# A change to a kernel

A Trainium2 kernel in raw Bass. Each change is traced through the code before it is run; then its result is given, and at the end why.

## The inputs

From the reference program:

~~~python
D_MODEL = 1024
BATCH = 1
SEQ = 256
DEPTH = 2
GRID_W = 64
CTX_LEN = 256
HEAD_DIM = 64
Q_BLOCK = 128
ROPE_BASE = 10000.0
EPS = 1e-6
NEG_INF = -1e30
N_MOD = 9
FFN_RES = 0.5
D_FF = 2816
MLA_HEADS = 8
MLA_Q_RANK = 256
MLA_KV_RANK = 128
MLA_NOPE = 64
MLA_ROPE = 32
MLA_V = 64
GQA_HEADS = 8
GQA_KV_HEADS = 2
SWA_HEADS = 8
SWA_KV_HEADS = 2
WINDOW = 128
NA_HEADS = 8
NA_ROWS = 8
NA_COLS = 16
N_AB = (DEPTH + 1) // 2
N_CD = DEPTH // 2
AB_IN = MLA_Q_RANK + MLA_KV_RANK + MLA_ROPE + (GQA_HEADS + 2 * GQA_KV_HEADS) * HEAD_DIM
AB_OUT = MLA_HEADS * MLA_V + GQA_HEADS * HEAD_DIM
CD_IN = (SWA_HEADS + 2 * SWA_KV_HEADS) * HEAD_DIM + 3 * NA_HEADS * HEAD_DIM
CD_OUT = (SWA_HEADS + NA_HEADS) * HEAD_DIM
kernel_name = 'hybrid_mla_gqa_swa_na_macaron_dit'
_drawn_inputs = setup_inputs
def setup_inputs(seed: int = 0) -> dict:
    key = jax.random.key(seed)
    ks = jax.random.split(key, 24)
    f32 = jnp.float32
    def nrm(k, shape, fan_in, s=1.0):
        return jax.random.normal(k, shape, f32) * (s * fan_in ** -0.5)
    def gain(k, shape):
        return 1.0 + 0.1 * jax.random.normal(k, shape, f32)
    return {
        'x': jax.random.normal(ks[0], (BATCH, SEQ, D_MODEL), f32),
        'c': jax.random.normal(ks[1], (BATCH, D_MODEL), f32),
        'ctx': jax.random.normal(ks[2], (BATCH, CTX_LEN, D_MODEL), f32),
        'c_ctx': jax.random.normal(ks[3], (D_MODEL,), f32),
        'ada_w': nrm(ks[4], (DEPTH, D_MODEL, N_MOD * D_MODEL), D_MODEL, 0.5),
        'ada_b': 0.02 * jax.random.normal(ks[5], (DEPTH, N_MOD * D_MODEL), f32),
        'norm_g': gain(ks[6], (DEPTH, 6, D_MODEL)),
        'ffn_w_gate': nrm(ks[7], (DEPTH, 2, D_MODEL, D_FF), D_MODEL),
        'ffn_w_up': nrm(ks[8], (DEPTH, 2, D_MODEL, D_FF), D_MODEL),
        'ffn_w_down': nrm(ks[9], (DEPTH, 2, D_FF, D_MODEL), D_FF),
        'ab_w_in': nrm(ks[10], (N_AB, D_MODEL, AB_IN), D_MODEL),
        'mla_q_norm': gain(ks[11], (N_AB, MLA_Q_RANK)),
        'mla_w_uq': nrm(ks[12], (N_AB, MLA_Q_RANK, MLA_HEADS * (MLA_NOPE + MLA_ROPE)), MLA_Q_RANK),
        'mla_kv_norm': gain(ks[13], (N_AB, MLA_KV_RANK)),
        'mla_w_ukv': nrm(ks[14], (N_AB, MLA_KV_RANK, MLA_HEADS * (MLA_NOPE + MLA_V)), MLA_KV_RANK),
        'gqa_q_norm': gain(ks[15], (N_AB, HEAD_DIM)),
        'gqa_k_norm': gain(ks[16], (N_AB, HEAD_DIM)),
        'ab_w_out': nrm(ks[17], (N_AB, AB_OUT, D_MODEL), AB_OUT),
        'cd_w_in': nrm(ks[18], (N_CD, D_MODEL, CD_IN), D_MODEL),
        'swa_sink': jax.random.normal(ks[19], (N_CD, SWA_HEADS), f32),
        'na_rpb': 0.1 * jax.random.normal(ks[20], (N_CD, NA_HEADS, 2 * NA_ROWS - 1, 2 * NA_COLS - 1), f32),
        'cd_w_out': nrm(ks[21], (N_CD, CD_OUT, D_MODEL), CD_OUT),
    }
def setup_inputs(seed=0):
    import zlib
    import numpy as np
    out = dict(_drawn_inputs(seed))
    spreads = {}
    factors = {'mla_q_norm': 5.154,
     'gqa_q_norm': 7.663,
     'gqa_k_norm': 5.726,
     'swa_sink': 8.0,
     'na_rpb': 8.0}
    for name, (base, spread) in spreads.items():
        noise = np.random.default_rng([zlib.crc32(name.encode()), seed]).standard_normal(out[name].shape)
        drawn = base * np.exp(spread * noise) if base else spread * noise
        out[name] = jnp.asarray(drawn.astype(out[name].dtype))
    for name, factor in factors.items():
        out[name] = (out[name] * factor).astype(out[name].dtype)
    return out
~~~

## The kernel

This version passes the check below. Parts that the changes do not touch are left out, as marked.

~~~python
import concourse.bass as bass
from concourse import mybir
from contextlib import ExitStack
import numpy as np
F32 = mybir.dt.float32
F32R = mybir.dt.float32r
ALU = mybir.AluOpType
ACT = mybir.ActivationFunctionType
AX_X = mybir.AxisListType.X
P = 128
D = 1024
KD = D // P
LAT = 256
CTX = 256
NT = LAT + CTX
DFF = 2816
NF = DFF // P
LAYERS = 2
EPS = 1e-6
UW = 2048
UF = UW // KD
GU_STEPS = DFF // UF
DOWN_UNITS = NF * D // UW
ADA_W = 512
ADA_CH = ADA_W // P
ADA_K = 2
ADA_PCS = KD // ADA_K
ADA_PRO = 4
ADA_ALL = LAYERS * 9 * D // ADA_W
ADA_FFN = 7
ADA_MIX = (15, 5)
DEEP = 3
POOL_CH = 6
HD = 64
QK = 96
MLA_SCALE = float(QK) ** -0.5
HD_SCALE = float(HD) ** -0.5
GRID = 64
NEG = -1e30
C_ADAB, C_NORM, C_C, C_CC, C_QN, C_KVN, C_GQ, C_GK = 0, 144, 240, 248, 256, 258, 259, 260
N_COLS = 264
K_ID, K_ONE, K_KEEP = 0, 128, 256
M_BLK, M_P64, M_P96, M_C64, M_S64, M_C96, M_S96, M_END0 = 0, 128, 256, 384, 640, 896, 1152, 1408
M_SWA, M_NA, M_END1 = 1408, 1920, 1984
# ... lines 45 to 59 left out
    def angles(rot):
        per_axis = rot // 2
        inv = np.float32(10000.0) ** (-np.arange(0, per_axis, 2, dtype=np.float32) / np.float32(per_axis))
        return np.concatenate([row[:, None] * inv, col[:, None] * inv], -1).astype(np.float32)
# ... lines 64 to 77 left out
    def __init__(self, names, base):
        self.value = {n: base + i + 1 for i, n in enumerate(names)}
        self.next = base
        self.end = base + len(names)
    def at(self, *name):
        return self.value[name]
    def did(self, sem, instruction, *name):
        self.next += 1
        assert self.value[name] == self.next, name
        instruction.then_inc(sem, 1)
# ... lines 88 to 131 left out
    waiting, flip = prep(1), None
# ... lines 133 to 162 left out
def pe_steps(t, layer):
    k = t[0]
    if k == "rank":
        return [("sum",) + t[1:]]
    if k == "norm":
        return [("sum",) + t[1:]]
    if k in ("proj", "rope", "score", "turn", "value"):
        return [t]
    return []
# ... lines 172 to 219 left out
def dit_kernel(nc, x, c, ctx_x, c_ctx, ada_w, ada_b, norm_g, ffn_w_gate, ffn_w_up, ffn_w_down,
# ... lines 221 to 223 left out
    with es:
        def sb(name, shape, dt=F32):
            return es.enter_context(nc.sbuf_tensor(name, shape, dt))
        def sem(name):
            return es.enter_context(nc.semaphore(name))
        X = sb("X", [P, KD, NT])
        raw = [sb(f"raw{s}", [P, UW]) for s in range(2)]
        wsp = [sb(f"wsp{s}", [P, 2, UW], F32R) for s in range(2)]
        with nc.sbuf_tensor("ada_raw", [P, 2, ADA_K, ADA_W], F32) as ada_raw:
            pass
        ada_lo = sb("ada_lo", [P, 2, ADA_K, ADA_W], F32R)
        with nc.sbuf_tensor("arow", [4, ADA_W], F32) as arow:
            pass
        ada_hi = sb("ada_hi", [P, ADA_K, ADA_W], F32R)
        T = [sb(f"T{i}", [P, NT]) for i in range(4)]
# ... lines 239 to 257 left out
        with nc.sbuf_tensor("Ysb", [P, KD, NT], F32) as Ysb:
            pass
        with nc.sbuf_tensor("h_whole", [P, KD, 2, NT], F32) as h_whole:
            pass
        H = sb("H", [P, KD, 2, NT], F32R)
        with nc.sbuf_tensor("ada_pro", [P, KD, ADA_PRO * ADA_W], F32) as ada_pro:
            pass
        with ExitStack() as pro:
            pro_lo = pro.enter_context(nc.sbuf_tensor("pro_lo", [P, KD, ADA_PRO * ADA_W], F32R))
            pro_hi = pro.enter_context(nc.sbuf_tensor("pro_hi", [P, KD, ADA_W], F32R))
        with ExitStack() as m0:
            def sm(name, shape, dt=F32):
                return m0.enter_context(nc.sbuf_tensor(name, shape, dt))
# ... lines 271 to 285 left out
        with ExitStack() as m1:
            def sm(name, shape, dt=F32):
                return m1.enter_context(nc.sbuf_tensor(name, shape, dt))
# ... lines 289 to 298 left out
        A = sb("A", [P, NF, 2, NT], F32R)
# ... lines 300 to 304 left out
        ps = [es.enter_context(nc.psum_tensor(f"ps{b}", [P, 512], F32)) for b in range(8)]
        rpb_win = nc.dram_tensor("rpb_win", (8, 7, GRID, 127), F32).ap()
# ... lines 307 to 310 left out
        w_in = [sem(f"w_in{s}") for s in range(2)]
        hi_ready = sem("hi_ready")
        lo_ready = sem("lo_ready")
# ... lines 314 to 338 left out
        y_done = sem("y_done")
# ... lines 340 to 357 left out
        mix_in = sem("mix_in")
        rq_ready = sem("rq_ready")
        mhalf_ready = sem("mhalf_ready")
        win_in = sem("win_in")
        toe_in = sem("toe_in")
        sink_in = sem("sink_in")
        toe_ready = sem("toe_ready")
        pe_step = sem("pe_step")
        act_step = sem("act_step")
        dve_step = sem("dve_step")
# ... lines 368 to 371 left out
        MIX_IN = (7, 9)
        base, phase = 0, []
# ... lines 374 to 379 left out
        def kview(ap, lo_, n):
            return ap.rearrange("(k p) n -> p k n", p=P)[:, :, lo_:lo_ + n]
# ... lines 382 to 388 left out
        def unit_width(n):
            for l in range(LAYERS):
                j = n - phase[3 * l + 1]
                if 0 <= j < MIX_IN[l]:
                    s = mix_src[l][j].shape
                    return s[1] * s[2]
            return UW
# ... lines 396 to 404 left out
        plans = []
# ... lines 406 to 413 left out
        unit_end = [
            {0: ("proj", "cq", 1), 1: ("proj", "kr", 0), 2: ("proj", "q", 7), 3: ("proj", "k", 7),
             4: ("proj", "bv", 0), 5: ("proj", "bq", 5), 6: ("proj", "bq", 7)},
            {0: ("proj", "cv", 0), 1: ("proj", "cq", 1), 2: ("proj", "dv", 1), 3: ("proj", "dv", 3),
             4: ("proj", "dk", 1), 5: ("proj", "cq", 3), 6: ("proj", "dk", 3), 7: ("proj", "dq", 5),
             8: ("proj", "dq", 7)},
        ]
        def work_order(l):
            o = []
            for t in plans[l][0]:
                if t[0] == "proj":
                    o.append((t, "dve", t))
                elif t[0] == "norm" and t[1] == "bq":
                    o.append((("sum",) + t[1:], "dve", ("squares",) + t[1:]))
                elif t[0] in ("rank", "norm"):
                    o.append((("sum",) + t[1:], "act", ("root",) + t[1:]))
                elif t[0] == "rope":
                    o.append((t, "dve", ("sin",) + t[1:]))
            return o
        work = [work_order(l) for l in range(LAYERS)]
        B_WORK, B_ADA, B_S, B_PT, B_O = (0, 1), 2, (3, 4, 5), 6, 7
        B_ADA_NORM = 6
        def work_bank(l, name):
            i = [u[0] for u in work[l]].index(name)
            return ps[B_WORK[i % len(B_WORK)]]
        NW_POST = (NT, NT, NT, NT, LAT, LAT)
        NW_PRE = (NT, NT, NT, NT, NT, LAT)
        def bank_of(ch):
            return (ch + 4) % 8
        PRO_BANKS = (4, 6, 7, 3)
        SUM_W = 64
        SS1, SS2 = 4, 5
        ada_cols = ada_w.rearrange("l (k p) n -> l p k n", p=P)
        def ada_landed(k):
            return ada_in[k % 2], 16 * (k // 2 + 1)
        ADA_SPLIT = ADA_FFN * ADA_PCS + 1
        def ada_load(eng, k):
            if k >= 2:
                eng.wait_ge(ada_mm, k - 1)
            l, c0 = divmod((ADA_PRO + k // ADA_PCS) * ADA_W, 9 * D)
            kk = ADA_K * (k % ADA_PCS)
            eng.dma_start(ada_raw[:, k % 2, :, :], ada_cols[l][:, kk:kk + ADA_K, c0:c0 + ADA_W]).then_inc(ada_landed(k)[0], 16)
        def x_landed(b, ch):
            if ch < POOL_CH:
                return x_ready, POOL_CH * b + ch + 1
            return xd_ready, (KD - POOL_CH) * b + ch - POOL_CH + 1
        def h_landed(r, ch):
            if ch < POOL_CH:
                return hl_ready, POOL_CH * r + ch + 1
            return hd_ready, (KD - POOL_CH) * r + ch - POOL_CH + 1
        def ada_blocks(m):
            return m // ADA_CH - ADA_PRO + 1
        def wviews(n, k):
            w = wsp[n % 2]
            width = unit_width(n)
            return [w[:, h, 0:width].rearrange("p (k n) -> p k n", k=k) for h in range(2)]
        block = es.enter_context(nc.Block())
        @block.sync
        def _(sp):
# ... lines 473 to 481 left out
            for r, g in ((3, gqa_q_norm), (4, gqa_k_norm)):
                for h in range(2):
                    sp.dma_start(rows[r:r + 1, 2, h * HD:(h + 1) * HD], g).then_inc(rows_in, 16)
            sp.dma_start(sinkc[:], swa_sink.broadcast_to([P, 8])).then_inc(sink_in, 16)
            xr = x[0].rearrange("(t p) n -> p t n", p=P)
            cr = ctx_x[0].rearrange("(t p) n -> p t n", p=P)
# ... lines 488 to 493 left out
            def free(n):
                sp.wait_ge(hi_ready, n - 1)
                sp.wait_ge(lo_ready, n - 1)
            def load(n, src, k):
                dst = raw[n % 2][:, 0:src.shape[1] * src.shape[2]].rearrange("p (k n) -> p k n", k=k)
                sp.dma_start(dst, src).then_inc(w_in[n % 2], 16)
            def ada_beside(r):
                for j in range(ADA_PCS):
                    if ada_norm[r] * ADA_PCS + j + 2 < (ADA_ALL - ADA_PRO) * ADA_PCS:
                        ada_load(sp, ada_norm[r] * ADA_PCS + j + 2)
            def ffn(n0, l, s):
# ... lines 505 to 507 left out
                if n0 == 0:
# ... lines 509 to 516 left out
                    with sp.Fori(0, ADA_FFN) as i:
                        for j in range(ADA_PCS):
                            sp.wait_ge(ada_mm, ADA_PCS * i + j + 1)
                            kk = ADA_K * ((2 + j) % ADA_PCS)
                            src = ada_cols[0][:, kk:kk + ADA_K, bass.ds((ADA_PRO + (2 + j) // ADA_PCS) * ADA_W + i * ADA_W, ADA_W)]
                            sp.dma_start(ada_raw[:, j % 2, :, :], src).then_inc(ada_in[j % 2], 16)
                            if j % 2 == 1:
                                part = j // 2
                                sp.wait_ge(hi_ready, 2 * i + part + 3)
                                sp.wait_ge(lo_ready, 2 * i + part + 3)
                                load(part, (gate, up)[part][:, :, bass.ds(i * UF + 2 * UF, UF)], KD)
                else:
# ... lines 529 to 532 left out
                with sp.Fori(ADA_FFN + 2 if n0 == 0 else 1, GU_STEPS) as i:
                    for j, w in enumerate((gate, up)):
                        sp.wait_ge(hi_ready, n0 + 2 * i + j - 1)
                        sp.wait_ge(lo_ready, n0 + 2 * i + j - 1)
                        load(n0 + j, w[:, :, bass.ds(i * UF, UF)], KD)
                n1 = n0 + 2 * GU_STEPS
                with sp.Fori(0, DOWN_UNITS // 2) as i:
                    for j in range(2):
                        sp.wait_ge(hi_ready, n1 + 2 * i + j - 1)
                        sp.wait_ge(lo_ready, n1 + 2 * i + j - 1)
                        load(n1 + j, down[:, bass.ds(4 * i + 2 * j, 2), :], 2)
                free(n1 + DOWN_UNITS - 1)
                load(n1 + DOWN_UNITS - 1, down[:, 2 * (DOWN_UNITS - 1):, :], 2)
            for l in range(LAYERS):
                ffn(phase[3 * l], l, 0)
                mc = (mc0, mc1)[l]
                n0 = phase[3 * l + 1]
                def mixer_unit(j):
                    free(n0 + j)
                    if j < MIX_IN[l]:
                        load(n0 + j, mix_src[l][j], mix_src[l][j].shape[1])
                    else:
                        f = 2 * (j - MIX_IN[l])
                        load(n0 + j, mix_out[l].rearrange("(f p) n -> p f n", p=P)[:, f:f + 2, :], 2)
                mixer_unit(0)
                mixer_unit(1)
                ada_beside(3 * l + 1)
                sp.wait_ge(y_done, 8 * (3 * l + 1))
                sp.dma_start(mc[:], consts[:, K_KEEP:K_KEEP + mc.shape[1]]).then_inc(mix_in, 16)
                mixer_unit(2)
                mixer_unit(3)
                for t in plans[l][0]:
                    if t[0] == "split":
                        mixer_unit(t[1] + 2)
                    elif t[0] == "ada" and t[1] + 2 < (ADA_ALL - ADA_PRO) * ADA_PCS:
                        ada_load(sp, t[1] + 2)
                ffn(phase[3 * l + 2], l, 1)
            for t in range(2):
                sp.wait_ge(o_ready, 2 * (t + 1))
                sp.dma_start(out[0, t * P:(t + 1) * P, :], outs[:, t, :]).then_inc(out_done, 16)
            sp.wait_ge(out_done, 32)
        @block.gpsimd
        def _(pool):
            def residual(b):
                w = NW_POST[b]
                for ch in range(POOL_CH):
                    pool.wait_ge(upd_ready, KD * b + ch + 1)
                    pool.tensor_tensor(X[:, ch, 0:w], X[:, ch, 0:w], Ysb[:, ch, 0:w], ALU.add).then_inc(x_ready, 1)
            def low(r):
                w = NW_PRE[r]
                for ch in range(POOL_CH):
                    pool.wait_ge(hh_ready, KD * r + ch + 1)
                    pool.tensor_tensor(H[:, ch, 1, 0:w], h_whole[:, ch, 1, 0:w], H[:, ch, 0, 0:w].bitcast(F32), ALU.subtract).then_inc(hl_ready, 1)
            low(0)
            for h in range(8):
                src = bass.AP(tensor=na_rpb.tensor, offset=na_rpb.offset + h * 465 + 4 * 31 + 15 - 63,
                              ap=[[31, 7], [0, GRID], [1, 127]])
                pool.dma_start(rpb_win[h], src).then_inc(win_in, 16)
            residual(0)
            low(1)
            ac, dv_ = plans[0][3], plans[0][4]
            pool.memset(mhalf[:], -0.5).then_inc(mhalf_ready, 1)
            for p in range(4, 8):
                pool.wait_ge(dve_step, dv_.at("squares", "bq", p))
                if p == 4:
                    pool.wait_ge(mhalf_ready, 1)
                if p >= 6:
                    pool.wait_ge(act_step, ac.at("exp", 8 * (p - 1) - 1))
                pool.tensor_tensor(rq[:, p % 2, :], ssq[:, p % 2, :], mhalf[:], ALU.pow).then_inc(rq_ready, 1)
            residual(1)
            low(2)
            residual(2)
            low(3)
            residual(3)
            low(4)
            pool.wait_ge(win_in, 16 * 8)
            pool.wait_ge(y_done, 8 * 4)
            for half in range(2):
                for h in range(8):
                    src = bass.AP(tensor=rpb_win.tensor,
                                  offset=rpb_win.offset + h * 7 * GRID * 127 + (1 - half) * GRID * 127 + 63,
                                  ap=[[126, GRID], [GRID * 127, 6], [1, GRID]])
                    pool.dma_start(toe[half * GRID:(half + 1) * GRID, h, :, :], src).then_inc(toe_in, 16)
            pool.wait_ge(toe_in, 16 * 16)
            pool.wait_ge(mix_in, 32)
            mask = mc1[:, M_NA:M_NA + GRID].rearrange("p (a n) -> p a n", a=1).broadcast_to([P, 6, GRID])
            for h in range(8):
                pool.tensor_tensor(toe[:, h, :, :], toe[:, h, :, :], mask, ALU.add).then_inc(toe_ready, 1)
            residual(4)
            low(5)
            residual(5)
        @block.tensor
        def _(pe):
            mm = nc.tensor.matmul
            def mm3(o, w, v, start, stop):
                mm(o, w[0], v[0], start=start, stop=False)
                mm(o, w[0], v[1], start=False, stop=False)
                return mm(o, w[1], v[0], start=False, stop=stop)
            def hl(t, k, c0, c1):
                return t[:, k, 0, c0:c1], t[:, k, 1, c0:c1]
            def ada_piece(slot, j, bank, split):
                for kk in range(ADA_K):
                    k = ADA_K * j + kk
                    start, stop = k == 0, k == KD - 1
                    o = ps[bank][0:4, :]
                    if split:
                        mm(o, sS[:, k, :], ada_hi[:, kk, :], start=start, stop=False)
                        last = mm(o, sS[:, k, :], ada_lo[:, slot, kk, :], start=False, stop=stop)
                    else:
                        last = mm(o, sT[:, k, :], ada_raw[:, slot, kk, :], start=start, stop=stop)
                last.then_inc(ada_mm, 1)
            def ada_fold(bank, ch, row):
                return mm(ps[bank][:, 2 * ch:2 * ch + 2], row, fold[:], start=True, stop=True)
            def ada_turn(bank):
                for ch in range(ADA_CH):
                    last = ada_fold(bank, ch, arow[:, ch * P:(ch + 1) * P])
                last.then_inc(ada_flip, 1)
            def sum_sq(ready, used, bank, b, ch, w):
                pe.wait_ge(ready, KD * b + ch + 1)
                for t in range(w // P):
                    last = mm(ps[bank][:, t * SUM_W:(t + 1) * SUM_W], T[ch % 2][:, t * P:(t + 1) * P], ones[:, 0:SUM_W],
                              start=ch == 0 and t == 0, stop=ch == KD - 1, skip_group_check=True)
                last.then_inc(used, 1)
            def spread_inv(n, bank, w):
                pe.wait_ge(diag_ready, n)
                mm(ps[bank][:, 0:w], ones, T[2][:, 0:w], start=True, stop=True).then_inc(spread, 1)
            def ada_beside(r, j):
                k = ada_norm[r] * ADA_PCS + j
                if k < ADA_SPLIT:
                    pe.wait_ge(ada_lo_ready, k + 1)
                else:
                    pe.wait_ge(*ada_landed(k))
                if j == 0:
                    pe.wait_ge(y_out, KD * r)
                ada_piece(k % 2, j, B_ADA_NORM, k < ADA_SPLIT)
            def pre_sums(r, w):
                for ch in range(KD):
                    if r and ch in (0, 2):
                        for j in {0: (0, 1), 2: (2,)}[ch]:
                            ada_beside(r, j)
                    sum_sq(sq2_ready, sq2_used, SS2, r, ch, w)
                if r:
                    ada_beside(r, 3)
                if r:
                    spread_inv(2 * r + 1, SS2, w)
                    pe.wait_ge(arow_ready, ada_norm[r] + 1)
                    ada_turn(B_ADA_NORM)
            def ffn(q, n0, r, l, s):
                w = NW_PRE[r]
                def gate_up(lo_, hi_, with_ada):
                    with pe.Fori(lo_, hi_) as i:
                        for part, (done, free) in enumerate(((gate_done, silu_done), (up_done, prod_done))):
                            pe.wait_ge(hi_ready, n0 + 2 * i + part + 1)
                            pe.wait_ge(lo_ready, n0 + 2 * i + part + 1)
                            W = wviews(n0 + part, KD)
                            for j in range(2):
# ... lines 689 to 710 left out
            def down(n1, units, b, w, q):
                def unit(n, f0, start, stop, pair=None):
                    pe.wait_ge(hi_ready, n + 1)
                    pe.wait_ge(lo_ready, n + 1)
                    W = wviews(n if pair is None else pair, 2)
                    for ch in range(KD):
# ... lines 717 to 748 left out
            def mixer(l, b):
# ... lines 750 to 756 left out
                def use(j):
                    pe.wait_ge(hi_ready, n0 + j + 1)
                    pe.wait_ge(lo_ready, n0 + j + 1)
                    return wviews(n0 + j, mix_src[l][j].shape[1])
                def features(o, W, c0, m, w, h_waits=False):
                    for k in range(KD):
                        if h_waits:
                            pe.wait_ge(*h_landed(b, k))
                        last = mm3(o, [W[h][:, k, c0:c0 + m] for h in range(2)], hl(H, k, 0, w), k == 0, k == KD - 1)
                    return last
                def by_token(o, W, c0, n, t):
                    for k in range(KD):
                        last = mm3(o, [x_ for x_ in hl(H, k, t * P, (t + 1) * P)], [W[h][:, k, c0:c0 + n] for h in range(2)],
                                   k == 0, k == KD - 1)
                    return last
                def work_free(name):
                    i = [u[0] for u in work[l]].index(name) - len(B_WORK)
                    if i >= 0:
                        _, eng, reader = work[l][i]
                        pe.wait_ge(act_step if eng == "act" else dve_step, (ac if eng == "act" else dv_).at(*reader))
                first_proj = work[l][0][0]
                for t in toks:
                    k = t[0]
                    if k == "proj":
# ... lines 781 to 790 left out
                        elif what == "va":
                            W = use(3)
# ... lines 793 to 796 left out
                        elif what == "q":
                            W = use(2)
# ... lines 799 to 802 left out
                        elif what == "k":
                            W = use(3)
# ... lines 805 to 809 left out
                        elif what in ("bv", "cv"):
                            W = use(4 if l == 0 else 0)
# ... lines 812 to 815 left out
                        elif what == "dv":
                            W = use(2 + j // 2)
# ... lines 818 to 944 left out
            def pro_turn(i):
                pe.wait_ge(pro_row, i + 1)
                for j in range(ADA_CH):
                    last = ada_fold(PRO_BANKS[0], ADA_CH * i + j, Ysb[0:4, i, j * P:(j + 1) * P])
                if i == ADA_PRO - 1:
                    last.then_inc(pro_flip, 1)
# ... lines 951 to 977 left out
        def _(act):
            A_ = nc.scalar.activation
            def copy(o, i):
                return A_(o, i, ACT.Copy)
            def split_hi(n, used, value, reg=None):
                if used is not None:
                    act.wait_ge(used, value)
                w = unit_width(n if reg is None else n + reg[1])
                act.wait_ge(w_in[n % 2], 16 * (n // 2 + 1) if reg is None else 16 * (n // 2 + reg[0] + 1))
                copy(wsp[n % 2][:, 0, 0:w], raw[n % 2][:, 0:w]).then_inc(hi_ready, 1)
            def post(b):
                w = NW_POST[b]
                A_(spare[:], epsc[:], ACT.Sqrt)
                for ch in range(KD):
                    act.wait_ge(y_out, KD * b + ch + 1)
                    if ch >= 2:
                        act.wait_ge(sq1_used, KD * b + ch - 1)
                    A_(T[ch % 2][:, 0:w], Ysb[:, ch, 0:w], ACT.Square).then_inc(sq1_ready, 1)
                act.wait_ge(sq1_used, KD * (b + 1))
                A_(rcol[:, 0:w // P], ps[SS1][:, 0:SUM_W * w // P:SUM_W], ACT.Sqrt, bias=epsc[:, 0:1], scale=1.0 / D).then_inc(root_ready, 1)
# ... lines 998 to 1010 left out
                    def row(i):
                        act.wait_ge(pro_mm, i + 1)
                        copy(Ysb[0:4, i, :], ps[PRO_BANKS[i]][0:4, :]).then_inc(pro_row, 1)
# ... lines 1014 to 1033 left out
            def ada_row(piece_count, bank):
                act.wait_ge(ada_mm, piece_count)
                copy(arow[:], ps[bank][0:4, :]).then_inc(arow_ready, 1)
            def ada_high(slot, landed, used, flipped=None):
                act.wait_ge(ada_in[slot], landed)
                if used is not None:
                    act.wait_ge(ada_mm, used)
                if flipped is not None:
                    act.wait_ge(ada_flip, flipped)
                copy(ada_hi[:], ada_raw[:, slot, :, :]).then_inc(ada_hi_ready, 1)
            def gate_up(q, n0, w):
                def steps(lo_, hi_, with_ada):
                    with act.Fori(lo_, hi_) as i:
# ... lines 1047 to 1055 left out
                        for j in range(2):
                            act.wait_ge(prod_done, q * NF + 2 * i + j + 3)
                            copy(A[:, bass.ds(2 * i + j, 1), 0, 0:w].rearrange("p a n -> p (a n)"), T[j][:, 0:w]).then_inc(ahi_done, 1)
                            if with_ada and j == 0:
                                ada_row(ADA_PCS * i + ADA_PCS, 4)
                                ada_high(0, 32 * i + 48, ADA_PCS * i + 4, i + 1)
                        split_hi(n0 + 3, up_done, q * NF + 2 * i + 2, reg=(i, 0))
                if q == 0:
                    steps(0, ADA_FFN, True)
                steps(ADA_FFN if q == 0 else 0, GU_STEPS, False)
            def down_splits(n1, units, d0, b):
                if units == DOWN_UNITS:
                    for u in range(2):
                        split_hi(n1 + u + 2, down_done, d0 + u + 1)
                    with act.Fori(1, 4) as i:
                        for j in range(2):
                            split_hi(n1 + 2 + j, down_done, d0 + 2 * i + j + 1, reg=(i, 0))
                    rest = (8, 9)
                else:
                    rest = range(units - 1)
                for u in rest:
                    if n1 + u + 2 < last_unit:
                        split_hi(n1 + u + 2, down_done, d0 + u + 1)
            def last_split(n1, units, b):
                if n1 + units + 1 < last_unit:
                    split_hi(n1 + units + 1, y_done, KD * (b + 1))
            def mixer(l, b):
                toks, items, pe, st, dv_ = plans[l]
                n0 = phase[b]
                pp, pt = probs[l], (pt0, pt1)[l]
                for t in toks:
                    k = t[0]
                    if k == "split":
                        split_hi(n0 + t[1], pe_step, pe.at(*unit_end[l][t[1] - 2]))
                    elif k == "proj" and t[1] == "bq":
                        act.wait_ge(pe_step, pe.at("proj", "bq", t[2]))
                        before = [u for u in toks[:toks.index(t)] if u[0] == "rope"][-1]
                        act.wait_ge(dve_step, dv_.at(*before))
                        st.did(act_step, A_(T[0][:], work_bank(l, ("proj", "bq", t[2]))[:], ACT.Square), "square", "bq", t[2], 0)
                    elif k in ("rank", "norm") and t[1] != "bq":
                        n = 2 if t[1] == "cq" else 1
                        src = {"cq": [qh0[0], qh0[1]], "ckv": [qh0[2]], "bk": [kbuf["bk"]]}.get(t[1]) or [qh0[t[2] % 2]]
                        for i in range(n):
                            act.wait_ge(dve_step, dv_.at("proj", t[1], i if t[1] == "cq" else t[2]))
                            name = ("square", t[1], t[2], i)
                            st.did(act_step, A_(T[i][:], src[i][:], ACT.Square), *name)
                        act.wait_ge(pe_step, pe.at("sum", t[1], t[2]))
                        d_ = {"cq": 2 * P, "ckv": P}.get(t[1], HD)
                        st.did(act_step, A_(Rm[:], work_bank(l, ("sum", t[1], t[2]))[:, 0:NT], ACT.Sqrt, bias=epsc[:, 0:1], scale=1.0 / d_), "root", *t[1:])
                        if k == "rank":
                            for i in range(n):
                                act.wait_ge(dve_step, dv_.at("scaled", t[1], i))
                                dst = cqn[:, i, 0, :] if t[1] == "cq" else ckvn[:, 0, :]
                                st.did(act_step, copy(dst, src[i][:]), "hi", t[1], i)
                    elif k == "score":
                        i = t[1]
                        p, e, tt = items[i]
                        k0_ = 0 if tt < 2 else LAT
                        sink = l == 1 and i < 16
                        scaled = l == 0 and i >= 32
                        act.wait_ge(dve_step, dv_.at("sinkmax" if sink else "scaledmax" if scaled else "max", i))
                        if i >= DEEP:
                            act.wait_ge(pe_step, pe.at("turn", i - DEEP))
                        st.did(act_step, A_(pp[i % DEEP][:, k0_:NT], ps[B_S[i % DEEP]][:, k0_:NT], ACT.Exp, bias=nmax[:, i % DEEP:i % DEEP + 1],
                                            scale=rq[:, p % 2, 2 * tt + e:2 * tt + e + 1] if scaled else 1.0,
                                            accum_out=psum_[:, i % DEEP:i % DEEP + 1]), "exp", i)
                        if sink:
                            st.did(act_step, A_(sexp[:, i % DEEP:i % DEEP + 1], sinkc[:, 2 * p + e:2 * p + e + 1], ACT.Exp,
                                                bias=nmax[:, i % DEEP:i % DEEP + 1]), "sinkexp", i)
                    elif k == "ada":
                        if (t[1] + 1) % ADA_PCS == 0:
                            ada_row(t[1] + 1, B_ADA)
                    elif k == "turn":
                        i = t[1]
                        a = 0 if items[i][2] < 2 else 2
                        act.wait_ge(pe_step, pe.at("turn", i))
                        if i >= 2:
                            act.wait_ge(pe_step, pe.at("value", i - 2))
                        st.did(act_step, copy(pt[i % 2][:, a:4, :].rearrange("p a n -> p (a n)"), ps[B_PT][:, a * P:NT]), "turn", i)
                    elif k == "out":
                        p = t[1]
                        w = NW_POST[b]
                        act.wait_ge(pe_step, pe.at("value", (p + 1) * (8 if l == 0 else 4) - 1))
                        st.did(act_step, copy(A[:, p, 0, 0:w], ps[B_O][:, 0:w]), "out", p)
            act.sem_inc(silu_done, 2)
# ... lines 1141 to 1168 left out
        def _(dve):
            TT, STT, TS = nc.vector.tensor_tensor, nc.vector.scalar_tensor_tensor, nc.vector.tensor_scalar
            gains = [0]
            def split_lo(n, reg=None):
                w = unit_width(n)
                dve.wait_ge(hi_ready, n + 1 if reg is None else reg + 1)
                TT(wsp[n % 2][:, 1, 0:w], raw[n % 2][:, 0:w], wsp[n % 2][:, 0, 0:w].bitcast(F32), ALU.subtract).then_inc(lo_ready, 1)
            def ada_low(slot, count):
                dve.wait_ge(ada_hi_ready, count)
                TT(ada_lo[:, slot, :, :], ada_raw[:, slot, :, :], ada_hi[:].bitcast(F32), ALU.subtract).then_inc(ada_lo_ready, 1)
            def ada_out(block, bank):
                dve.wait_ge(ada_flip, block + 1)
                m = bass.ds((ADA_PRO + block) * ADA_CH, ADA_CH)
                bias = cols[:, m].rearrange("p (a b) -> p a b", b=1).broadcast_to([P, ADA_CH, 2])
                got = ps[bank][:, 0:2 * ADA_CH].rearrange("p (a b) -> p a b", b=2)
                TT(mod[:, m, :], got, bias, ALU.add).then_inc(mod_ready, 1)
            def norm_cols(l, i):
                g = cols[:, C_NORM + l * 48 + i * 8:C_NORM + l * 48 + i * 8 + 8]
                return g.rearrange("p (a b) -> p a b", b=1).broadcast_to([P, KD, 2])
            def invert(count, w):
                dve.wait_ge(root_ready, count)
                nc.vector.reciprocal(rinv[:, 0:w // P], rcol[:, 0:w // P]).then_inc(inv_ready, 1)
                dve.wait_ge(inv_ready, count)
                for t in range(w // P):
                    last = TS(T[2][:, t * P:(t + 1) * P], ident, rinv[:, t:t + 1], None, ALU.mult)
                last.then_inc(diag_ready, 1)
            def gain(ins):
                gains[0] += 1
                ins.then_inc(gain_ready, 1)
            def post(b, inv):
# ... lines 1199 to 1203 left out
                for ch in range(KD):
                    dve.wait_ge(y_done, KD * b + ch + 1)
                    nc.vector.tensor_copy(Ysb[:, ch, 0:w], ps[bank_of(ch)][:, 0:w]).then_inc(y_out, 1)
                dve.wait_ge(gain_ready, gains[0])
                invert(inv, w)
                dve.wait_ge(spread, inv)
                R = ps[SS1]
# ... lines 1211 to 1216 left out
                for ch in range(POOL_CH, KD):
                    TT(X[:, ch, 0:w], X[:, ch, 0:w], Ysb[:, ch, 0:w], ALU.add).then_inc(xd_ready, 1)
            def pre(r, inv):
                w = NW_PRE[r]
# ... lines 1221 to 1228 left out
                R = ps[SS2]
                def high(ch):
                    dve.wait_ge(hv_ready, KD * r + ch + 1)
                    nc.vector.tensor_copy(H[:, ch, 0, 0:w], h_whole[:, ch, 1, 0:w]).then_inc(hh_ready, 1)
# ... lines 1233 to 1238 left out
                for ch in range(POOL_CH, KD):
                    dve.wait_ge(hh_ready, KD * r + ch + 1)
                    TT(H[:, ch, 1, 0:w], h_whole[:, ch, 1, 0:w], H[:, ch, 0, 0:w].bitcast(F32), ALU.subtract).then_inc(hd_ready, 1)
                if r:
                    ada_out(ada_norm[r], B_ADA_NORM)
            def gate_up(q, n0, w, l, s):
                def steps(lo_, hi_, with_ada):
                    with dve.Fori(lo_, hi_) as i:
# ... lines 1247 to 1259 left out
                        for j in range(2):
                            dve.wait_ge(ahi_done, q * NF + 2 * i + j + 1)
                            o = A[:, bass.ds(2 * i + j, 1), 1, 0:w].rearrange("p a n -> p (a n)")
                            hi = A[:, bass.ds(2 * i + j, 1), 0, 0:w].rearrange("p a n -> p (a n)")
                            TT(o, T[j][:, 0:w], hi.bitcast(F32), ALU.subtract).then_inc(alo_done, 1)
                        split_lo(n0 + 3, n0 + 3 + 2 * i)
                if q == 0:
# ... lines 1267 to 1280 left out
                        split_lo(n1 + u + 2)
            def last_split(n1, units):
                if n1 + units + 1 < last_unit:
                    split_lo(n1 + units + 1)
            def mixer(l, b):
                toks, items, pe, ac, st = plans[l]
                n0 = phase[b]
                mc = (mc0, mc1)[l]
                qh, kh, pp = (qh0, kh0, probs[0]) if l == 0 else (qh1, None, probs[1])
                kd_ = (kdup0, kdup1)[l]
                tiles = 4 if l == 0 else 2
                dve.wait_ge(mix_in, 16 * (l + 1))
                dve.wait_ge(sink_in, 16)
                for t in toks:
                    k = t[0]
                    if k == "split":
                        split_lo(n0 + t[1])
                    elif k == "flip":
                        ada_out(t[1], B_ADA)
                    elif k == "proj":
                        o = work_bank(l, t)
                        what, j = t[1:]
                        dve.wait_ge(pe_step, pe.at(*t))
                        if what == "q":
                            if j >= 4:
                                dve.wait_ge(pe_step, pe.at("score", (j // 2 - 1) * 8 - 1))
                            last = TS(qh[j % 4][0:QK, :], o[0:QK, :], MLA_SCALE, None, ALU.mult)
                        elif what == "k":
                            if j >= 4:
                                dve.wait_ge(pe_step, pe.at("score", (j // 2 - 1) * 8 - 1))
                            last = nc.vector.tensor_copy(kh[j % 4][0:HD, :], o[0:HD, :])
                        elif (l, what) == (0, "cq"):
                            last = nc.vector.tensor_copy(qh[j][:], o[:])
# ... lines 1314 to 1320 left out
                        elif what in ("bk", "ck"):
                            if what == "bk":
                                dve.wait_ge(pe_step, pe.at("score", 8 * 3 - 1))
                            last = nc.vector.tensor_copy(kbuf[what][:], o[:])
                        elif what in ("bv", "cv"):
                            last = nc.vector.tensor_copy((vb if l == 0 else cv)[:, :, :].rearrange("p a n -> p (a n)"), o[:])
                        elif what == "bq":
                            if j == 4 or j == 5:
                                dve.wait_ge(pe_step, pe.at("score", 8 * 4 - 1) if j == 5 else pe.at("score", 8 * 3 - 1))
                            else:
                                dve.wait_ge(pe_step, pe.at("score", (j - 1) * 8 - 1))
                            dve.wait_ge(act_step, ac.at("square", "bq", j, 0))
                            last = TS(qh[j % 2][:], o[:], cols[:, C_GQ:C_GQ + 1], None, ALU.mult)
                        elif what == "dv":
# ... lines 1335 to 1339 left out
                        else:
                            if j >= 2:
                                dve.wait_ge(pe_step, pe.at("score", (j - 1) * 4 - 1))
                            last = TS(qh[j % 2][:], o[:, 0:LAT], HD_SCALE, None, ALU.mult)
                        st.did(dve_step, last, *t)
                    elif k == "norm" and t[1] == "bq":
                        p = t[2]
                        dve.wait_ge(pe_step, pe.at("sum", "bq", p))
                        if p >= 6:
                            dve.wait_ge(rq_ready, p - 5)
                        st.did(dve_step, TS(ssq[:, p % 2, :], work_bank(l, ("sum", "bq", p))[:, 0:8], HD * EPS, None, ALU.add),
                               "squares", "bq", p)
                    elif k in ("rank", "norm"):
                        what, j = t[1:]
                        n = 2 if what == "cq" else 1
                        dve.wait_ge(act_step, ac.at("root", what, j))
                        st.did(dve_step, nc.vector.reciprocal(Rm[:], Rm[:]), "inv", what, j)
                        dve.wait_ge(dve_step, st.at("inv", what, j))
# ... lines 1358 to 1360 left out
                        else:
# ... lines 1362 to 1366 left out
                            for i in range(n):
                                hi, lo_ = (cqn[:, i, 0, :], cqn[:, i, 1, :]) if what == "cq" else (ckvn[:, 0, :], ckvn[:, 1, :])
                                dve.wait_ge(act_step, ac.at("hi", what, i))
                                st.did(dve_step, TT(lo_, src[i][:], hi.bitcast(F32), ALU.subtract), "lo", what, i)
                    elif k == "rope":
# ... lines 1372 to 1375 left out
                        else:
                            g, cc, ss = slice(0, P), M_C64, M_S64
                            tgt = kbuf.get(what, qh[j % 2])
                        dve.wait_ge(pe_step, pe.at(*t))
                        st.did(dve_step, TT(T[0][g, 0:LAT], work_bank(l, t)[g, 0:LAT], mc[g, ss:ss + LAT], ALU.mult), "sin", what, j)
                        st.did(dve_step, TT(T[1][g, 0:LAT], tgt[g, 0:LAT], mc[g, cc:cc + LAT], ALU.mult), "cos", what, j)
# ... lines 1382 to 1393 left out
                    elif k == "score":
# ... lines 1395 to 1397 left out
                        S = ps[B_S[i % DEEP]]
                        dve.wait_ge(pe_step, pe.at(*t))
                        if l == 1:
                            if i == 16:
# ... lines 1402 to 1496 left out
_INS = ['x', 'c', 'ctx', 'c_ctx', 'ada_w', 'ada_b', 'norm_g', 'ffn_w_gate', 'ffn_w_up', 'ffn_w_down',
        'ab_w_in', 'mla_q_norm', 'mla_w_uq', 'mla_kv_norm', 'mla_w_ukv', 'gqa_q_norm', 'gqa_k_norm',
        'ab_w_out', 'cd_w_in', 'swa_sink', 'na_rpb', 'cd_w_out']
def kernel(**inputs):
# ... lines 1501 to 1506 left out
    for name in _INS:
        a = _np.ascontiguousarray(inputs[name])
        arrays[f"in_{name}"] = a
        args.append(nc.dram_tensor(f"in_{name}", a.shape, _mybir.dt.from_np(a.dtype), kind="ExternalInput").ap())
    k = constants()
    arrays["in_consts"] = k
    args.append(nc.dram_tensor("in_consts", k.shape, _mybir.dt.float32, kind="ExternalInput").ap())
    args.append(nc.dram_tensor("out_0", (1, LAT, D), _mybir.dt.float32, kind="ExternalOutput").ap())
# ... lines 1515 to 1518 left out
~~~

## The check

Each version is built for the chip and then run in the instruction-level simulator with its race detector on. The run must end, and the outputs must be finite and agree with the reference within bounds. A version can fail by a data race, a semaphore race, a deadlock, NaN or inf, wrong values, a read of memory that it has not written, or a refusal by the build. The simulator fills memory that was never written with NaN and refuses most reads of bytes that still belong to an earlier tile. The race detector takes semaphore waits and drains, with what follows from them, as order. Queue order serves between TensorE's matmuls and transposes, except in the row-tile case below; on another engine it does not order a compute instruction's write after an earlier compute instruction's read, whatever the distance. It also counts as data races, when nothing orders them, two engines on one PSUM bank and 32-partition quadrant, reads included; two matmuls from different row tiles of one tiling mode into one bank and quadrant; and two Pool instructions in which different Q7 cores both read or both write the same 16 partitions, the cores being counted from each operand's start partition. A wait on an engine's compute instruction covers its earlier compute instructions. Most reads of SBUF or PSUM bytes last written under another tensor's name are refused, padding included.

## Change 1, to the kernel above

~~~diff
--- before.py
+++ after.py
@@ -561,6 +561,14 @@
                 sp.dma_start(mc[:], consts[:, K_KEEP:K_KEEP + mc.shape[1]]).then_inc(mix_in, 16)
                 mixer_unit(2)
                 mixer_unit(3)
+                if l == 1:
+                    sp.wait_ge(win_in, 16 * 8)
+                    for half in range(2):
+                        for h in range(8):
+                            src = bass.AP(tensor=rpb_win.tensor,
+                                          offset=rpb_win.offset + h * 7 * GRID * 127 + (1 - half) * GRID * 127 + 63,
+                                          ap=[[126, GRID], [GRID * 127, 6], [1, GRID]])
+                            sp.dma_start(toe[half * GRID:(half + 1) * GRID, h, :, :], src).then_inc(toe_in, 16)
                 for t in plans[l][0]:
                     if t[0] == "split":
                         mixer_unit(t[1] + 2)
@@ -583,6 +591,36 @@
                 for ch in range(POOL_CH):
                     pool.wait_ge(hh_ready, KD * r + ch + 1)
                     pool.tensor_tensor(H[:, ch, 1, 0:w], h_whole[:, ch, 1, 0:w], H[:, ch, 0, 0:w].bitcast(F32), ALU.subtract).then_inc(hl_ready, 1)
+            def bias_masks():
+                pool.wait_ge(toe_in, 16 * 16)
+                pool.wait_ge(mix_in, 32)
+                mask = mc1[:, M_NA:M_NA + GRID].rearrange("p (a n) -> p a n", a=1).broadcast_to([P, 6, GRID])
+                for h in range(8):
+                    pool.tensor_tensor(toe[:, h, :, :], toe[:, h, :, :], mask, ALU.add).then_inc(toe_ready, 1)
+            def mixer(l, b):
+                toks, _, pe, ac, dv_ = plans[l]
+                n0 = phase[b]
+                if l == 0:
+                    pool.memset(mhalf[:], -0.5).then_inc(mhalf_ready, 1)
+                for t in toks:
+                    if t[0] == "split":
+                        n, w = n0 + t[1], unit_width(n0 + t[1])
+                        pool.wait_ge(pe_step, pe.at(*unit_end[l][t[1] - 2]))
+                        pool.wait_ge(w_in[n % 2], 16 * (n // 2 + 1))
+                        pool.tensor_copy(wsp[n % 2][:, 0, 0:w], raw[n % 2][:, 0:w]).then_inc(hi_ready, 1)
+                        pool.wait_ge(hi_ready, n + 1)
+                        pool.tensor_tensor(wsp[n % 2][:, 1, 0:w], raw[n % 2][:, 0:w], wsp[n % 2][:, 0, 0:w].bitcast(F32),
+                                           ALU.subtract).then_inc(lo_ready, 1)
+                        if l == 1 and t[1] == 3:
+                            bias_masks()
+                    elif t[:2] == ("norm", "bq"):
+                        p = t[2]
+                        pool.wait_ge(dve_step, dv_.at("squares", "bq", p))
+                        if p == 4:
+                            pool.wait_ge(mhalf_ready, 1)
+                        if p >= 6:
+                            pool.wait_ge(act_step, ac.at("exp", 8 * (p - 1) - 1))
+                        pool.tensor_tensor(rq[:, p % 2, :], ssq[:, p % 2, :], mhalf[:], ALU.pow).then_inc(rq_ready, 1)
             low(0)
             for h in range(8):
                 src = bass.AP(tensor=na_rpb.tensor, offset=na_rpb.offset + h * 465 + 4 * 31 + 15 - 63,
@@ -590,34 +628,14 @@
                 pool.dma_start(rpb_win[h], src).then_inc(win_in, 16)
             residual(0)
             low(1)
-            ac, dv_ = plans[0][3], plans[0][4]
-            pool.memset(mhalf[:], -0.5).then_inc(mhalf_ready, 1)
-            for p in range(4, 8):
-                pool.wait_ge(dve_step, dv_.at("squares", "bq", p))
-                if p == 4:
-                    pool.wait_ge(mhalf_ready, 1)
-                if p >= 6:
-                    pool.wait_ge(act_step, ac.at("exp", 8 * (p - 1) - 1))
-                pool.tensor_tensor(rq[:, p % 2, :], ssq[:, p % 2, :], mhalf[:], ALU.pow).then_inc(rq_ready, 1)
+            mixer(0, 1)
             residual(1)
             low(2)
             residual(2)
             low(3)
             residual(3)
             low(4)
-            pool.wait_ge(win_in, 16 * 8)
-            pool.wait_ge(y_done, 8 * 4)
-            for half in range(2):
-                for h in range(8):
-                    src = bass.AP(tensor=rpb_win.tensor,
-                                  offset=rpb_win.offset + h * 7 * GRID * 127 + (1 - half) * GRID * 127 + 63,
-                                  ap=[[126, GRID], [GRID * 127, 6], [1, GRID]])
-                    pool.dma_start(toe[half * GRID:(half + 1) * GRID, h, :, :], src).then_inc(toe_in, 16)
-            pool.wait_ge(toe_in, 16 * 16)
-            pool.wait_ge(mix_in, 32)
-            mask = mc1[:, M_NA:M_NA + GRID].rearrange("p (a n) -> p a n", a=1).broadcast_to([P, 6, GRID])
-            for h in range(8):
-                pool.tensor_tensor(toe[:, h, :, :], toe[:, h, :, :], mask, ALU.add).then_inc(toe_ready, 1)
+            mixer(1, 4)
             residual(4)
             low(5)
             residual(5)
@@ -1085,9 +1103,7 @@
                 pp, pt = probs[l], (pt0, pt1)[l]
                 for t in toks:
                     k = t[0]
-                    if k == "split":
-                        split_hi(n0 + t[1], pe_step, pe.at(*unit_end[l][t[1] - 2]))
-                    elif k == "proj" and t[1] == "bq":
+                    if k == "proj" and t[1] == "bq":
                         act.wait_ge(pe_step, pe.at("proj", "bq", t[2]))
                         before = [u for u in toks[:toks.index(t)] if u[0] == "rope"][-1]
                         act.wait_ge(dve_step, dv_.at(*before))
@@ -1293,9 +1309,7 @@
                 dve.wait_ge(sink_in, 16)
                 for t in toks:
                     k = t[0]
-                    if k == "split":
-                        split_lo(n0 + t[1])
-                    elif k == "flip":
+                    if k == "flip":
                         ada_out(t[1], B_ADA)
                     elif k == "proj":
                         o = work_bank(l, t)
~~~

### Trace

1. The diff, hunk by hunk.
 - SP: for l == 1, the 16 `toe` DMAs move here after `mixer_unit(3)`, behind `win_in` 128. They raise `toe_in`.
 - Pool definitions: `bias_masks` (`toe`, `mc1`, `toe_ready`) and `mixer`, which does the weight splits (`raw`, `wsp`, `hi_ready`, `lo_ready`) and the `rq` powers.
 - Pool body: inline memset, powers, DMAs and masks become `mixer(0, 1)` and `mixer(1, 4)`.
 - ACT mixer: `split_hi` removed, together with its waits on `pe_step` and `w_in`.
 - DVE mixer: `split_lo` removed, together with its wait on `hi_ready`.

2. Does the moved `toe` load start too early? The removed Pool wait was `y_done` 8 * 4 = 32. SP has already executed `sp.wait_ge(y_done, 8 * (3 * l + 1))`, which is 32 at l = 1. `mc1` is loaded behind the same wait, and `m1` shares its base with `A`. `win_in` 128 covers all eight DRAM writes. The source and destination patterns are unchanged, and `toe_in` is waited only at its full 256. This closes.

3. Can SP and Pool block each other through `toe`? `mixer_unit(2)` and `mixer_unit(3)` wait for `hi_ready` and `lo_ready` counts n0+1 and n0+2. Those belong to units n0 and n0+1, still split by ACT and DVE at the end of the previous down phase. SP then issues the toe DMAs behind `win_in` 128, without waiting for Pool's mixer splits. Pool reaches `bias_masks` only after split 3, whose data SP loaded before the toe DMAs. No cycle shows; `mix_in` 32 is also raised earlier.

4. Are the new Pool instructions legal? `raw` and `wsp` are SBUF, and GpSimd may read and write SBUF. `tensor_copy` with F32 in and F32R out has the output type that `low` already writes. The subtract reads partitions 0 to 127 that the copy wrote, one core's share each, and `pool.wait_ge(hi_ready, n + 1)` stands between them. The two write different halves of `wsp`.

5. Does a Pool split overwrite weights still in use? Split j writes the slot of unit j-2. It waits for `pe.at(*unit_end[l][t[1] - 2])`, as ACT did: l = 0, split 2 waits for `("proj","cq",1)`; split 8 waits for `("proj","bq",7)`. `w_in[n % 2]` at 16 * (n // 2 + 1) is the same landing count as before. The slot itself is clean at that point.

6. Does moving the powers into token order hang Pool? For p = 6, Pool waits for `squares` 6 on DVE, which waits for `rq_ready` 1, the p = 4 power. The wait for exp 39 stands in token order with the other engines. A split token ahead of a norm waits for an earlier projection and for its load on `w_in`. `mixer_tokens` is partly left out, so its exact order is not visible; the printed waits show no cycle.

7. `hi_ready` and `lo_ready` now have two incrementing engines each. Formerly ACT alone raised `hi_ready` and DVE alone raised `lo_ready`, so a count named one unit. Now each handover needs an ordering edge. Sizes: GU_STEPS = 2816/256 = 11, so 22 units plus DOWN_UNITS = 11 makes 33 per FFN. Mixers have 7+4 and 9+4 units. If phases are packed, the second mixer has n0 = 33+11+33+33 = 110; the argument depends only on offsets.

8. Handover into the mixer. ACT raises `hi_ready` for unit n0+1 in `last_split`. Pool raises it for n0+2 after the mixer's second projection. Can Pool's come first? The projection needs H, whose `hh_ready` comes from DVE after `hv_ready`. Where ACT calls `last_split` against its part of `pre` is left out, so this edge is not decided here.

9. Middle of the mixer. Pool does splits 2, 3, ... in its own order: at n0 = 110, split 5 is unit 115, raising `hi_ready` to 116 and then `lo_ready` to 116. All increments in that stretch come from one engine. Nothing is found there.

10. Handover out of mixer 0. Split 8 is followed by the out projection. If its token precedes norm bq 7, the `rq_ready` increment for p = 7 comes later on Pool, and the ACT exponentials that scale by `rq` would lie behind it. This path plausibly orders the handover; the token order and DVE score lines are left out.

11. Handover out of mixer 1. Here there is no `bq` norm. `unit_end[1][8]` is `("proj","dq",7)`, so split 10 handles unit 120 = n1+1, with n1 = 119. Pool raises `hi_ready` 120 to 121, then `lo_ready` to 121. Pool's next work is `residual(4)`, which waits for `upd_ready` of the following post.
 ACT then runs `down_splits` with units = 4: `rest = range(units - 1)`, first call `split_hi(n1 + 2, down_done, d0 + 1)`, unit 121. What does `down_done` d0+1 imply? PE's unit 119 waits `pe.wait_ge(hi_ready, n + 1)` and the same for `lo_ready`, 120. That covers Pool's unit 119, not unit 120.

12. Could another edge cover unit 120? The remaining ACT wait is `w_in[1]` for unit 121. SP's load of 121 waits in `free(121)` for counts 120 only, again unit 119. `toe_ready` comes from masks after split 3, before split 10. DVE and ACT score waits concern the step counts `pe_step`, `act_step` and `dve_step`, and PE at `dq` 7 precedes Pool's split. No printed line makes ACT's split of 121 wait for Pool's split of 120.

13. Consequence. PE's wait for unit 120 is `hi_ready` >= 121. It can be met by Pool's increment for 120 or by ACT's for 121, starting from 120. SP's `free(122)` waits for the same 121 before overwriting `raw[0]`, which is Pool's source. On `lo_ready`, DVE's `split_lo(121)` waits for `hi_ready` 122, which counts both hi increments but not Pool's subtract. DVE's increment can therefore also stand in for Pool's at 121. In time Pool is probably far ahead, since attention lies between, but the detector takes waits, not durations, as order.

14. Weighing: layout, operands, toe loads and slots hold. The missing edge at the end of mixer 1 leaves two engines' increments able to meet one wait on both semaphores. The raw and wsp hazards are possible consequences of the same gap. The forecast is a semaphore race, with values likely right on the simulated timing.

Verdict before the run: it fails with a semaphore race (chance of passing: 10 in 100).

### Result

The version failed with a semaphore race.

~~~text
SemaphoreRace: Activation (I-8700) increments semaphore 109:hi_ready from 121 to 122 and is not ordered after SP (I-618)'s wait for it >= 121, which can be met by Pool (I-915) (incremented it to 121) and also by this update: on hardware the wait may pass after either.
~~~

## Trying a fix

Steps 11 to 13 found it: Activation's 122 on `hi_ready` lacks order after Pool's 121, which SP's wait counts; `lo_ready` has the same gap. Both outgoing handovers need Pool's count before ACT's split; the incoming ones likely need DVE's before Pool's.

~~~diff
--- before.py
+++ after.py
@@ -608,4 +608,6 @@
                         pool.wait_ge(pe_step, pe.at(*unit_end[l][t[1] - 2]))
                         pool.wait_ge(w_in[n % 2], 16 * (n // 2 + 1))
+                        pool.wait_ge(hi_ready, n)
+                        pool.wait_ge(lo_ready, n)
                         pool.tensor_copy(wsp[n % 2][:, 0, 0:w], raw[n % 2][:, 0:w]).then_inc(hi_ready, 1)
                         pool.wait_ge(hi_ready, n + 1)
@@ -1091,4 +1093,6 @@
                     rest = (8, 9)
                 else:
+                    act.wait_ge(hi_ready, n1 + 2)
+                    act.wait_ge(lo_ready, n1 + 2)
                     rest = range(units - 1)
                 for u in rest:
~~~

ACT's waits at `n1 + 2` are 42 and 121, exactly Pool's last counts. Its next `hi_ready` increment therefore follows both Pool increments, and DVE inherits that order through its wait for 122. Pool's waits at `n` do the same on entry. Each counts only earlier splits, so no cycle shows. The remaining risk is a second fault in left-out lines, such as a wait that relied on ACT or DVE having done a mixer split. Chance of passing: 82 in 100.

The patched version passed the check.

The run confirms that the patch removes the reported race and exposes no other; the patched version was not run on a chip. It cures the fault with more waits than needed: after `lo_ready` 121, ACT's `hi_ready` wait adds nothing. That "Both outgoing handovers need" this is unproven for mixer 0, and Pool's entry waits guess at left-out lines. ACT's next split can no longer overlap Pool's last.

## Why change 1 failed

For a wait for at least a count, an increment that the wait did not count, and that could meet it in place of one it counted, is safe only when it is ordered after that wait, or after the increments that the wait counted. Before the change ACT alone raised `hi_ready` and DVE alone `lo_ready`, so each count named one unit. Whether a chip run would be harmed is unclear: Pool would have to lag behind the attention phase for SP to overwrite `raw[0]` under it.

The trace in hindsight. Steps 11 to 13 decided it and hold: 33 + 11 + 33 + 33 = 110 and 110 + 9 = 119 give unit 120 to Pool and unit 121 to ACT.

Step 13's second race, on `lo_ready`, has no opening in the patched version: DVE's increment for 121 follows ACT's split, which now follows Pool's subtract.

Steps 6, 8 and 10 rested on left-out token order or `pre` lines. The patched version adds order at both handovers of mixer 0, at the exit with 33 + 7 + 2 = 42.

To carry over. When part of a counted stream of work moves to another engine, check at each handover every wait that the old producer's last increment can meet: the new producer's first increment must be ordered after that wait or after the increments it counted, on every semaphore they now share.
